# A change to a kernel

A Trainium2 kernel in raw Bass. Each change is traced through the code before it is run; then its result is given, and at the end why.

## The inputs

From the reference program:

~~~python
D_MODEL = 1024
BATCH = 1
SEQ = 2048
DEPTH = 2
GRID_W = 64
CTX_LEN = 256
HEAD_DIM = 64
N_Q_HEADS = 12
N_KV_HEADS = 4
Q_PER_KV = N_Q_HEADS // N_KV_HEADS
ATTN_W = N_Q_HEADS * HEAD_DIM
KV_W = N_KV_HEADS * HEAD_DIM
ROPE_THETA = 10000.0
ROPE_PAIRS = HEAD_DIM // 4
Q_BLOCK = 128
N_FGROUPS = 4
FGROUP_W = 64
FNET_W = N_FGROUPS * FGROUP_W
EVEN_MIX_W = ATTN_W + FNET_W
EVEN_IN_W = 2 * ATTN_W + 2 * KV_W + 2 * FNET_W
EVEN_SPLITS = [ATTN_W, 2 * ATTN_W, 2 * ATTN_W + KV_W, 2 * ATTN_W + 2 * KV_W, 2 * ATTN_W + 2 * KV_W + FNET_W]
MLSTM_HEADS = 4
MLSTM_HEAD_DIM = 256
MLSTM_W = MLSTM_HEADS * MLSTM_HEAD_DIM
CHUNK = 128
N_GATES = 4 * MLSTM_HEADS
ODD_IN_W = 5 * MLSTM_W + N_GATES
ODD_SPLITS = [MLSTM_W, 2 * MLSTM_W, 3 * MLSTM_W, 4 * MLSTM_W, 5 * MLSTM_W]
N_EVEN = (DEPTH + 1) // 2
N_ODD = DEPTH // 2
ALPHA = (2.0 * DEPTH) ** 0.25
BETA = (8.0 * DEPTH) ** -0.25
EPS = 1e-6
kernel_name = 'hybrid_gqa_fnet_mlstm_prefix_dit'
_drawn_inputs = setup_inputs
def setup_inputs(seed: int = 0) -> dict:
    key = jax.random.key(seed)
    ks = jax.random.split(key, 17)
    nrm = lambda k, shape, std: jax.random.normal(k, shape, jnp.float32) * std
    lin = jnp.linspace(3.0, 6.0, MLSTM_HEADS, dtype=jnp.float32)
    zer = jnp.zeros((MLSTM_HEADS,), jnp.float32)
    gate_base = jnp.concatenate([zer, lin, zer, lin])
    return {
        'x': nrm(ks[0], (BATCH, SEQ, D_MODEL), 1.0),
        'c': nrm(ks[1], (BATCH, D_MODEL), 1.0),
        'ctx': nrm(ks[2], (BATCH, CTX_LEN, D_MODEL), 1.0),
        'c_ctx': nrm(ks[3], (D_MODEL,), 1.0),
        'ada_w': nrm(ks[4], (DEPTH, D_MODEL, 3 * D_MODEL), 0.5 * D_MODEL ** -0.5),
        'ada_b': nrm(ks[5], (DEPTH, 3 * D_MODEL), 0.02),
        'post_ln_gain': 1.0 + nrm(ks[6], (DEPTH, D_MODEL), 0.02),
        'post_ln_bias': nrm(ks[7], (DEPTH, D_MODEL), 0.02),
        'even_w_in': nrm(ks[8], (N_EVEN, D_MODEL, EVEN_IN_W), D_MODEL ** -0.5),
        'even_q_gain': 1.0 + nrm(ks[9], (N_EVEN, HEAD_DIM), 0.02),
        'even_k_gain': 1.0 + nrm(ks[10], (N_EVEN, HEAD_DIM), 0.02),
        'even_f_gain': 1.0 + nrm(ks[11], (N_EVEN, N_FGROUPS, FGROUP_W), 0.02),
        'even_w_fmix': nrm(ks[12], (N_EVEN, N_FGROUPS, FGROUP_W, FGROUP_W), FGROUP_W ** -0.5),
        'even_w_out': nrm(ks[13], (N_EVEN, EVEN_MIX_W, D_MODEL), BETA * EVEN_MIX_W ** -0.5),
        'odd_w_in': nrm(ks[14], (N_ODD, D_MODEL, ODD_IN_W), D_MODEL ** -0.5),
        'odd_gate_bias': gate_base + nrm(ks[15], (N_ODD, N_GATES), 0.1),
        'odd_w_out': nrm(ks[16], (N_ODD, MLSTM_W, D_MODEL), BETA * MLSTM_W ** -0.5),
    }
def setup_inputs(seed=0):
    import zlib
    import numpy as np
    out = dict(_drawn_inputs(seed))
    spreads = {}
    factors = {'even_q_gain': 8.0, 'even_k_gain': 8.0, 'even_f_gain': 21.807}
    for name, (base, spread) in spreads.items():
        noise = np.random.default_rng([zlib.crc32(name.encode()), seed]).standard_normal(out[name].shape)
        drawn = base * np.exp(spread * noise) if base else spread * noise
        out[name] = __import__('jax').numpy.asarray(drawn.astype(out[name].dtype))
    for name, factor in factors.items():
        out[name] = (out[name] * factor).astype(out[name].dtype)
    return out
~~~

## The kernel

This version passes the check below. Parts that the changes do not touch are left out, as marked.

~~~python
from contextlib import ExitStack
import numpy as np
import concourse.bass as bass
from concourse import mybir
F32 = mybir.dt.float32
F32R = mybir.dt.float32r
ALU = mybir.AluOpType
ACT = mybir.ActivationFunctionType
AX = mybir.AxisListType
P = 128
D = 1024
KD = D // P
SEQ, CTX = 2048, 256
T = SEQ + CTX
NT = T // P
CT = CTX // P
LT = SEQ // P
GRID_W = 64
HD = 64
NQ, NKV = 12, 4
QPK = NQ // NKV
QW, KVW, FW = NQ * HD, NKV * HD, 256
MH, MD = 4, 256
W0_COLS = 2560
W1_COLS = 5 * D
CH = 512
# ... lines 27 to 31 left out
VW = HD
class Memory:
    def __init__(self, nc):
        self.nc, self.stack, self.all, self.sems = nc, ExitStack(), ExitStack(), []
    def sb(self, name, shape, dt=F32):
        return self.stack.enter_context(self.nc.sbuf_tensor(name, shape, dt))
    def ps(self, name, shape=(P, 512)):
        return self.stack.enter_context(self.nc.psum_tensor(name, list(shape), F32))
    def sem(self, name, count=None):
        new = [self.nc.alloc_semaphore(name if count is None else f"{name}{i}") for i in range(count or 1)]
        self.sems += new
        return new[0] if count is None else new
# ... lines 44 to 46 left out
    def end(self):
        self.stack.close()
        self.stack = ExitStack()
        if self.sems:
            self.nc.all_engine_barrier()
            self.nc.clear_and_free_semaphores(self.sems)
            self.nc.all_engine_barrier()
            self.sems = []
class Steps:
    def __init__(self, eng, sem, base=0):
        self.eng, self.sem, self.base, self.n = eng, sem, base, 0
# ... lines 58 to 68 left out
        self.wbuf, self.bias = m.sb(tag + "w", [P, nbuf, KD // 2, CH]), m.sb(tag + "bias", [1, 2, CH])
        self.rows, self.grow = m.sb(tag + "rows", [P, CH]), m.sb(tag + "grow", [2, CH])
# ... lines 71 to 74 left out
        self.row_out, self.stored, self.done = m.sem(tag + "row_out"), m.sem(tag + "stored"), m.sem(tag + "done")
    def load(self, eng, i):
        l, c, h = self.pieces[i]
        if i >= self.nbuf:
            eng.wait_ge(self.mm, i - self.nbuf + 1)
        src = self.a["ada_w"][l, h * 512:(h + 1) * 512, c * CH:(c + 1) * CH]
        eng.dma_start(self.wbuf[:, i % self.nbuf], src.rearrange("(k p) n -> p k n", p=P)).then_inc(self.ld[i % self.nbuf], 16)
        if h == 0:
            n = i // 2
            if n >= 2:
                eng.wait_ge(self.mm, 2 * n - 2)
            eng.dma_start(self.bias[:, n % 2, :], self.a["ada_b"][l:l + 1, c * CH:(c + 1) * CH]).then_inc(self.b_ld[n % 2], 16)
# ... lines 87 to 117 left out
    def store(self, act, n):
        l, c = self.chunks[n]
        if self.turns[n]:
            return
        r = n - sum(self.turns[:n])
        act.wait_ge(self.row_mm, r + 1)
        act.wait_ge(self.stored, 16 * r)
        self.nc.scalar.activation(self.grow[:], self.prow[0:2, :], ACT.Copy).then_inc(self.row_out, 1)
        act.wait_ge(self.row_out, r + 1)
        act.dma_start(self.s["gates"][l, :, (c - 4) * CH:(c - 3) * CH], self.grow[:]).then_inc(self.stored, 16)
# ... lines 128 to 135 left out
    def all_stored(self, act):
        act.wait_ge(self.stored, 16 * (len(self.chunks) - sum(self.turns)))
# ... lines 138 to 192 left out
        self.gain_ld, self.ld, self.stored = m.sem("hq_gain_ld"), m.sem("hq_ld", 3), m.sem("hq_stored")
# ... lines 194 to 200 left out
    def load(self, sp, t):
        if t >= 3:
            sp.wait_ge(self.sq_done, t - 2)
            sp.wait_ge(self.px_done, t - 2)
            sp.wait_ge(self.table_done, t - 2)
        sp.dma_start(self.x[:, t % 3, 0:QW], self.s["proj0"][t * P:(t + 1) * P, 0:QW]).then_inc(self.ld[t % 3], 16)
        sp.dma_start(self.rope[:, t % 3], self.a["rope"][t * P:(t + 1) * P]).then_inc(self.ld[t % 3], 16)
    def loaded(self, eng, t):
        eng.wait_ge(self.ld[t % 3], 32 * (t // 3) + 32)
    def store(self, sp, t):
        sp.wait_ge(self.hi_done, t + 1)
        sp.wait_ge(self.lo_done, t + 1)
        pairs = self.s["q"].rearrange("(i e) (w d) n -> e w d i n", e=2, w=2)
        for e in range(2):
            for w, part in enumerate((self.hi, self.lo)):
                sp.dma_start(pairs[e, w, :, :, t * P:(t + 1) * P],
                             part[e * HD:(e + 1) * HD].rearrange("p b i n -> p (b i) n").bitcast(F32)).then_inc(self.stored, 16)
# ... lines 218 to 228 left out
    def constants(self, dve):
        self.nc.vector.memset(self.eps[:], HD * EPS).then_inc(self.const, 1)
        self.nc.vector.memset(self.power[:], -0.5).then_inc(self.const, 1)
# ... lines 232 to 249 left out
    def sums(self, dve, t):
        dve.wait_ge(self.sq_done, t + 1)
        if t >= 2:
            dve.wait_ge(self.rs_done, t - 1)
        self.nc.vector.tensor_reduce(self.ss[:, t % 2].rearrange("p (s h) -> p s h", s=3), self.sq, AX.X, ALU.add).then_inc(self.ss_done, 1)
# ... lines 255 to 284 left out
class GateRows:
    def __init__(self, nc, m, s, cols, dec, room, tp, hf):
        self.nc, self.s, self.cols, self.dec, self.tp, self.hf = nc, s, cols, dec, tp, hf
# ... lines 288 to 307 left out
        self.end = (slice(P - 1, P), slice(0, 1))
# ... lines 309 to 314 left out
    def load(self, sp):
        for d in range(2):
            for kind, row in enumerate((8 + 4 * d, 4 * d)):
                for g in range(4):
                    src = self.s["graw"][32 * g + row:32 * g + row + MH, :].rearrange("h (c n) -> (h c) n", n=P)
                    sp.dma_start(self.parts[d][kind][:, g, :], src).then_inc(self.ld, 16)
# ... lines 321 to 372 left out
    def scans(self, dve):
        V, do = self.nc.vector, self.do
        for d in range(2):
            dve.wait_ge(self.f_sum[d], 2)
            dve.wait_ge(self.i_sum[d], 2)
            step = 1 if d == 0 else -1
# ... lines 379 to 424 left out
        for sem in self.hf:
# ... lines 426 to 432 left out
    def columns(self, dve):
        V, do, cols = self.nc.vector, self.do, self.cols
# ... lines 435 to 440 left out
def projections(nc, m, a, s, keep, layer, cols=None, dec=None):
# ... lines 442 to 444 left out
    NCH = (W0_COLS, W1_COLS)[layer] // CH
    GATED = (3, 6)[layer]
    NAR = CH if L0 else CH // 2
    steps = [(c, t) for c in range(NCH) for t in range(0 if L0 or c < 4 else CT, NT)]
# ... lines 449 to 451 left out
    K, RING, NST, NACC, PIECES, NX = len(steps), 3 if L0 else 4, 3, 3, 2, 3
# ... lines 453 to 487 left out
    out_done, out_act, stored, warm_done = m.sem(tag + "out"), m.sem(tag + "out_act"), m.sem(tag + "stored", NST), m.sem(tag + "warm_d")
# ... lines 489 to 504 left out
    with nc.Block() as block:
        @block.sync
        def _(sp):
# ... lines 508 to 515 left out
            for k, (c, t) in enumerate(steps):
# ... lines 517 to 525 left out
                if turned_q[k]:
                    row, token = c * CH - C1_Q + (k - pair_of[k]) * 2 * P, (steps[pair_of[k]][1] - CT) * P
# ... lines 528 to 691 left out
        def _(dve):
# ... lines 693 to 721 left out
            def out_of_psum(k):
# ... lines 723 to 728 left out
                st = stage[:, k % NST, :]
# ... lines 730 to 836 left out
class SecondProjection:
# ... lines 838 to 842 left out
    def __init__(self, nc, m, a, s):
        self.nc, self.a, self.s, self.stack, self.rows = nc, a, s, ExitStack(), ExitStack()
# ... lines 845 to 917 left out
    def w_add(self, eng, p, i, parts=range(4)):
# ... lines 919 to 938 left out
        if p is not None and i in self.SUMS:
# ... lines 940 to 953 left out
    def constants(self, pool):
        self.nc.gpsimd.memset(self.half[:], -0.5).then_inc(self.ready, 1)
        self.nc.gpsimd.memset(self.eps[:], EPS).then_inc(self.ready, 1)
# ... lines 957 to 977 left out
def queries_and_sums(nc, m, a, s, keep, w):
    tag, NX, RING, NH, NACC, NST = "pa_", 2, 4, 4, 3, 3
    TOK, PAIRS, LAT = w.tokens, w.pairs, w.latent
# ... lines 981 to 984 left out
    sums = m.sb(tag + "sums", [P, 2, 4, P])
# ... lines 986 to 991 left out
    hi_done, lo_done, mm_done, out_done, stored = m.sem(tag + "hi"), m.sem(tag + "lo"), m.sem(tag + "mm"), m.sem(tag + "out"), m.sem(tag + "stored", NST)
# ... lines 993 to 1006 left out
    with nc.Block() as block:
        @block.sync
        def _(sp):
# ... lines 1010 to 1012 left out
            def rows(pair):
# ... lines 1014 to 1025 left out
            def query_out(k):
                pair, step = divmod(k, 4)
                sp.wait_ge(out_done, k + 1)
                row, token = step * 2 * P, (TOK[2 * pair] - CT) * P
# ... lines 1030 to 1186 left out
        def _(pe):
# ... lines 1188 to 1205 left out
            def query_step(k):
                pair, step = divmod(k, 4)
# ... lines 1208 to 1236 left out
def seven_products(nc, m, s, keep, w, cols, dec):
# ... lines 1238 to 1255 left out
    stored = m.sem(tag + "stored", 4)
# ... lines 1257 to 1269 left out
    with nc.Block() as block:
        @block.sync
        def _(sp):
            def store(kind, u):
                p, pair = UNITS[u]
                t = w.tokens[2 * pair] + kind // 2
                width = CH // 2 if gated[u] else CH
                at = w.COLUMNS[p] + kind % 2 * width
                finished(sp, kind, u)
                sp.dma_start(s["proj1"][t * P:(t + 1) * P, at:at + width], out[:, kind, 0:width]).then_inc(stored[kind], 16)
# ... lines 1280 to 1305 left out
        def _(act):
            def load(g):
                u, i = divmod(g, 7)
                if g >= NSTG:
                    act.wait_ge(lo_done, g - NSTG + 1)
                act.dma_start(stg[:, g % NSTG].rearrange("p k n -> p (k n)"), s["hsum"][UNITS[u][1], w.ROWS[i]]).then_inc(ld[g % NSTG], 16)
# ... lines 1312 to 1369 left out
        def _(pool):
# ... lines 1371 to 1373 left out
            def gate(kind, u):
# ... lines 1375 to 1377 left out
                G.tensor_tensor(o[:, Z], o[:, Z], f[:, Z], ALU.mult).then_inc(z_done[kind], 1)
                pool.wait_ge(z_done[kind], n + 1)
                G.tensor_tensor(o[:, O], o[:, Z], f[:, O], ALU.mult).then_inc(gate_done[kind], 1)
# ... lines 1381 to 1467 left out
        def _(pe):
            for j in range(N):
                u, i = divmod(j, 7)
                p = UNITS[u][0]
                if gate_step(j) == 22:
                    gr.turned(pe, keep["ident"])
# ... lines 1474 to 1483 left out
def second_projection(nc, m, a, s, keep, cols, dec, w):
    w.weights(m)
    outer, m.stack = m.stack, ExitStack()
    queries_and_sums(nc, m, a, s, keep, w)
    m.free()
    w.rows.close()
    seven_products(nc, m, s, keep, w, cols, dec)
    m.free()
    m.stack = outer
    m.end()
# ... lines 1494 to 1497 left out
def over_turns(eng, count, before, body, after=None):
# ... lines 1499 to 1506 left out
    if after:
        after()
def tile(fn, count, n, p, v, step):
    q = (p + step) % 2
# ... lines 1511 to 1516 stand in the diff
    WIDE = C_GATE - QW
    V_AT, U_AT = C_V - QW, C_U - QW
    raw = m.sb("hd_raw", [P, NR_RAW, WIDE])
    rope = m.sb("hd_rope", [P, NR_RAW, 2, 32])
# ... lines 1521 to 1524 left out
    px = m.sb("hd_px", [P, 2, NKV, HD])
    turn = m.sb("hd_turn", [P, NKV, HD])
    rot = m.sb("hd_rot", [P, 2, NKV, 2, HD])
    un = m.sb("hd_un", [P, 2, FW])
    gk, gf = m.sb("hd_gk", [P, HD]), m.sb("hd_gf", [P, FW])
    rows = m.sb("hd_rows", [P, T // 2], F32R)
    tk = [m.ps(f"hd_tk{i}") for i in range(2)]
    gain_ld, fgain_ld, ld = m.sem("hd_gain_ld"), m.sem("hd_fgain_ld"), m.sem("hd_ld", NR_RAW)
    fixed_done, g_done, gf_done, table_done = (m.sem("hd_" + x) for x in ("fixed", "g", "gf", "table_done"))
    sq_done, eps_done, rs_done = (m.sem("hd_" + x) for x in ("sq_done", "eps_done", "rs_done"))
    px_done, turn_done, rot_done, un_done = (m.sem("hd_" + x) for x in ("px_done", "turn_done", "rot_done", "un_done"))
    tk_done, khi_done, klo_done, rows_done, row_ld = (m.sem("hd_" + x) for x in ("tk_done", "khi_done", "klo_done", "rows_done", "row_ld"))
    un_stored = m.sem("hd_un_stored", 2)
# ... lines 1538 to 1543 stand in the diff
            def load(n):
                sp.dma_start(raw[:, n % NR_RAW, :], s["proj0"][n * P:(n + 1) * P, QW:C_GATE]).then_inc(ld[n % NR_RAW], 16)
                sp.dma_start(rope[:, n % NR_RAW], a["rope"][n * P:(n + 1) * P]).then_inc(ld[n % NR_RAW], 16)
            load(0)
            sp.dma_start(mod.sel[:], a["mod_sel"]).then_inc(mod.const, 16)
            sp.dma_start(mod.sil[:], s["sil"]).then_inc(mod.const, 16)
            for n in range(NR_RAW):
# ... lines 1551 to 1557 stand in the diff
                    sp.wait_ge(un_done, NU * (n + 1))
                    sp.wait_ge(table_done, n + 1)
# ... lines 1560 to 1570 stand in the diff
            def squares(n):
                act.wait_ge(ld[n % NR_RAW], 32 * (n // NR_RAW) + 32)
                if n >= 2:
                    act.wait_ge(rs_done, n - 1)
                if n:
                    act.wait_ge(sq_done, n)
                r = raw[:, n % NR_RAW, :]
                nc.scalar.activation(vres[:, n].rearrange("p h d -> p (h d)"), r[:, V_AT:U_AT], ACT.Copy)
                for i in range(NS):
                    at = i * HD if i < NKV else U_AT + (i - NKV) * HD
                    x = nc.scalar.activation(sq[:, i, :], r[:, at:at + HD], ACT.Square, accum_out=ss[:, n % 2, i:i + 1])
                x.then_inc(sq_done, 1)
            def high_part(n):
                act.wait_ge(tk_done, n + 1)
                nc.scalar.activation(kres[:, 0:NKV, n * P:(n + 1) * P], four(tk[n % 2]), ACT.Copy).then_inc(khi_done, 1)
            act.dma_start(gk[:], a["qk_gain"][:, QW:QW + HD].broadcast_to([P, HD])).then_inc(gain_ld, 16)
            act.dma_start(gf[:], a["f_gain"].broadcast_to([P, FW])).then_inc(fgain_ld, 16)
            squares(0)
            for n in range(NT):
                if n + 1 < NT:
                    squares(n + 1)
                if n:
# ... lines 1593 to 1601 stand in the diff
            def tables(n):
                pool.wait_ge(ld[n % NR_RAW], 32 * (n // NR_RAW) + 32)
                if n >= 2:
                    pool.wait_ge(px_done, n - 1)
                nc.gpsimd.tensor_tensor(table[:, n % 2].rearrange("p c (i d) -> p c i d", i=2), rope[:, n % NR_RAW].unsqueeze(2).broadcast_to([P, 2, 2, 32]),
                                        gk[:].rearrange("p (i d) -> p i d", i=2).unsqueeze(1).broadcast_to([P, 2, 2, 32]), ALU.mult).then_inc(table_done, 1)
# ... lines 1608 to 1620 left out
            pool.wait_ge(g_done, 1)
            tables(0)
            norms(0)
            for n in range(NT):
                if n + 1 < NT:
# ... lines 1626 to 1631 stand in the diff
        def _(dve):
# ... lines 1633 to 1638 stand in the diff
            def products(n):
                p = n % 2
                dve.wait_ge(table_done, n + 1)
                if n:
                    dve.wait_ge(turn_done, 2 * n)
                x = raw[:, n % NR_RAW, 0:KVW].rearrange("p (h d) -> p h d", d=HD)
                V.tensor_tensor(px[:], x.unsqueeze(1).broadcast_to([P, 2, NKV, HD]),
                                table[:, p].unsqueeze(2).broadcast_to([P, 2, NKV, HD]), ALU.mult).then_inc(px_done, 1)
# ... lines 1647 to 1652 left out
            def scaled(n):
# ... lines 1654 to 1658 left out
                V.tensor_tensor(rot[:, p], turn[:].unsqueeze(2).broadcast_to([P, NKV, 2, HD]),
                                rs[:, p, 0:NKV].unsqueeze(2).unsqueeze(3).broadcast_to([P, NKV, 2, HD]), ALU.mult).then_inc(rot_done, 1)
            def normal(n):
# ... lines 1662 to 1664 left out
                for i in range(NU):
                    V.scalar_tensor_tensor(un[:, p, i * HD:(i + 1) * HD], raw[:, n % NR_RAW, U_AT + i * HD:U_AT + (i + 1) * HD],
                                           rs[:, p, NKV + i:NKV + i + 1], gf[:, i * HD:(i + 1) * HD], ALU.mult, ALU.mult).then_inc(un_done, 1)
            def low_part(n):
                dve.wait_ge(khi_done, n + 1)
                V.tensor_tensor(kres[0:HD, NKV:2 * NKV, n * P:(n + 1) * P], four(tk[n % 2])[0:HD],
                                kres[0:HD, 0:NKV, n * P:(n + 1) * P].bitcast(F32), ALU.subtract).then_inc(klo_done, 1)
            dve.wait_ge(gain_ld, 16)
            V.tensor_scalar(gk[:], gk[:], float(HD) ** 0.5, None, ALU.mult).then_inc(g_done, 1)
# ... lines 1674 to 1676 left out
            V.tensor_scalar(gf[:], gf[:], float(HD) ** 0.5, None, ALU.mult).then_inc(gf_done, 1)
            dve.wait_ge(gf_done, 1)
            for n in range(NT):
                if n:
                    products(n)
                    turned(n)
                scaled(n)
# ... lines 1684 to 1690 stand in the diff
            for n in range(NT):
                p = n % 2
                pe.wait_ge(rot_done, n + 1)
                if n >= 2:
                    pe.wait_ge(klo_done, n - 1)
                    pe.wait_ge(khi_done, n - 1)
# ... lines 1697 to 1708 stand in the diff
    LAT = NP > 1
    TOTAL = NKV * NB
    RING, QB = 6, 2 if LAT else TOTAL
    U = 3 if LAT else 1
# ... lines 1713 to 1719 left out
    qa, qb = m.sb(tag + "qa", [P, QB, W], F32R), m.sb(tag + "qb", [P, QB, W], F32R)
    qx = m.sb(tag + "qx", [P, QB, W], F32R) if LAT else qa
    e = m.sb(tag + "e", [P, RING, 2, W])
    mx = m.sb(tag + "mx", [P, NX])
    negm = m.sb(tag + "negm", [P, QB, nq], F32R)
    acc_d, acc_p = m.sb(tag + "acc_d", [P, 2, W]), m.sb(tag + "acc_p", [P, 2, W])
    asum, ot = m.sb(tag + "asum", [P, 2, W]), m.sb(tag + "ot", [P, 2, W])
    rden = m.sb(tag + "rden", [P, nq])
    NO = 2 if LAT else TOTAL
    o = m.sb(tag + "o", [P, NO, nq, HD])
    fold, ones = m.sb(tag + "fold", [P, P]), m.sb(tag + "ones", [P, 1])
    st = [m.ps(tag + f"st{i}", (P, 2, 512)) for i in range(2)]
    slots = [m.ps(tag + f"sx{i}") for i in range(3)]
    acc = m.ps(tag + "acc")
    fo = slots[2]
    NSX = 3 if LAT else 2
    assert not LAT or (NX + 1) % NSX == 0 and NX % NSX == 2
    fold_ld, ones_done, zero_done = m.sem(tag + "fold_ld"), m.sem(tag + "ones"), m.sem(tag + "zero")
    x_ld, q_ld, row_ld = (m.sem(tag + x, QB) for x in ("x_ld", "q_ld", "row_ld"))
    sx_mm, sx_max, negm_done = m.sem(tag + "sx_mm"), m.sem(tag + "sx_max"), m.sem(tag + "negm")
    st_mm, e_done, pv_mm = m.sem(tag + "st_mm"), m.sem(tag + "e"), m.sem(tag + "pv_mm")
    add_d, add_p, comb_done, asum_done = (m.sem(tag + x) for x in ("add_d", "add_p", "comb", "asum"))
    ot_done, fold_mm, rden_done, o_done = (m.sem(tag + x) for x in ("ot", "fold_mm", "rden", "o"))
    stored = m.sem(tag + "stored", 2)
    fixed = lambda n: isinstance(n, int)
    def over_blocks(eng, body):
# ... lines 1746 to 1750 left out
        for g in range(NKV):
# ... lines 1752 to 1760 left out
    use = lambda n, v: (v if LAT else 0)
    pair = lambda p, j: (NP * p + j) % RING
    prev_p = lambda p, back: (p - back) % 2 if LAT else p - back
    with nc.Block() as block:
        @block.sync
        def _(sp):
            sp.dma_start(fold[:], a["fold"]).then_inc(fold_ld, 16)
            def load_x(n, p):
                h = n // nb
                cols = bass.ds((q0 + (n % nb) * nq) * P, W)
                sp.dma_start(qx[:, p, :].bitcast(F32), s["q"][bass.ds(h, 1), :, cols].rearrange("h p n -> p (h n)")).then_inc(x_ld[p], 16)
            def load(n, p):
                h = n // nb
                cols = bass.ds((q0 + (n % nb) * nq) * P, W)
                sp.dma_start(qa[:, p, :].bitcast(F32), s["q"][bass.ds(h, 1), :, cols].rearrange("h p n -> p (h n)")).then_inc(q_ld[p], 16)
                sp.dma_start(qb[0:HD, p, :].bitcast(F32), s["q"][bass.ds(h, 1), 0:HD, cols].rearrange("h p n -> p (h n)")).then_inc(q_ld[p], 16)
            def row(n, p):
                sp.wait_ge(negm_done, n + 1)
                if fixed(n) and n == 0:
                    sp.wait_ge(zero_done, 1)
                for i in range(nq):
                    sp.dma_start(qb[HD:HD + 1, p, i * P:(i + 1) * P].bitcast(F32), negm[:, p, i:i + 1].bitcast(F32)).then_inc(row_ld[p], 16)
            def store(n, p):
                sp.wait_ge(o_done, n + 1)
                h = n // nb
                rows = bass.ds((q0 + (n % nb) * nq) * P, W)
                sp.dma_start(s["attn"][rows, bass.ds(h * HD, HD)].rearrange("(t p) d -> p t d", p=P), o[:, p % NO]).then_inc(stored[p % 2], 16)
            for n in range(QB):
                if LAT:
                    load_x(n, n)
                load(n, n)
            if LAT:
                row(0, 0)
            def body(g, n, p, v, nxt):
                more = LAT and not (fixed(n) and n + 2 >= TOTAL)
                if more:
                    sp.wait_ge(sx_mm, (n + 1) * NX)
# ... lines 1798 to 1802 left out
                if more:
                    sp.wait_ge(st_mm, (n + 1) * NP)
# ... lines 1805 to 1810 left out
        def _(act):
            def weights(n, p, j):
                k = n * NP + j
                act.wait_ge(st_mm, k + 1)
                if not (fixed(k) and k < RING):
                    act.wait_ge(pv_mm, k - RING + 1)
                    if not LAT:
                        act.wait_ge(asum_done, k - RING + 1)
# ... lines 1819 to 1824 left out
                nc.scalar.activation(e[:, pair(p, j), :, :], st[(NP * p + j) % 2][:, :, 0:W], ACT.Exp).then_inc(e_done, 1)
            def out(n, p):
                act.wait_ge(pv_mm, (n + 1) * NP)
                if not (fixed(n) and n < 2):
                    act.wait_ge(fold_mm, n - 1)
                nc.scalar.activation(ot[:, p % 2, :], acc[:, 0:W], ACT.Copy).then_inc(ot_done, 1)
# ... lines 1831 to 1838 left out
        def _(pool):
            nc.gpsimd.memset(ones[:], 1.0).then_inc(ones_done, 1)
            def sums(n, p):
                pool.wait_ge(e_done, n * NP + 6)
                if not (fixed(n) and n == 0):
                    pool.wait_ge(asum_done, n)
                nc.gpsimd.tensor_tensor(acc_p[:], e[:, pair(p, 2)], e[:, pair(p, 5)], ALU.add).then_inc(add_p, 1)
                for i, j in enumerate(IN_POOL[2:]):
                    pool.wait_ge(e_done, n * NP + j + 1)
# ... lines 1848 to 1853 left out
                if not (fixed(n) and n < 2):
                    pool.wait_ge(fold_mm, n - 1)
                nc.gpsimd.tensor_tensor(asum[:, p % 2, :], acc_p[:, 0, :], acc_p[:, 1, :], ALU.add).then_inc(asum_done, 1)
# ... lines 1857 to 1860 left out
            else:
                pool.wait_ge(zero_done, 1)
                for n in range(TOTAL):
                    pool.wait_ge(negm_done, n + 1)
                    for i in range(nq):
                        pool.dma_start(qb[HD:HD + 1, n, i * P:(i + 1) * P].bitcast(F32), negm[:, n, i:i + 1].bitcast(F32)).then_inc(row_ld[n], 16)
        @block.vector
        def _(dve):
# ... lines 1869 to 1875 left out
            def bias(n, p, v):
                dve.wait_ge(sx_max, (n + 1) * NX)
                if not (fixed(n) and n < QB):
                    dve.wait_ge(row_ld[p], v * (16 * nq))
                V.tensor_reduce(negm[:, p, :], mx[:].rearrange("p (s c) -> p s c", s=nq), AX.X, ALU.max, negate=True).then_inc(negm_done, 1)
# ... lines 1881 to 1889 left out
            def norm(n, p, v):
                dve.wait_ge(fold_mm, n + 1)
                V.reciprocal(rden[:], fo[:, 0:nq * (HD + 1)].rearrange("p (s d) -> p s d", s=nq)[:, :, HD]).then_inc(rden_done, 1)
                dve.wait_ge(rden_done, n + 1)
                if LAT and not (fixed(n) and n < 2):
                    dve.wait_ge(stored[p % 2], v * 16)
                V.tensor_tensor(o[:, p % NO], fo[:, 0:nq * (HD + 1)].rearrange("p (s d) -> p s d", s=nq)[:, :, 0:HD],
                                rden[:].unsqueeze(2).broadcast_to([P, nq, HD]), ALU.mult).then_inc(o_done, 1)
# ... lines 1898 to 1930 left out
        def _(pe):
            mm = nc.tensor.matmul
            def high_scores(n, p, v, g, x):
                if x == 0:
                    pe.wait_ge(x_ld[p], (v + 1) * 16) if LAT else pe.wait_ge(q_ld[p], 32)
                if not (fixed(n) and n == 0 and x < NSX):
                    pe.wait_ge(sx_max, n * NX + (min(x - 1, 0) if LAT and x < NSX else x + 1 - NSX))
                if LAT and x == 2 and not (fixed(n) and n < 3):
                    pe.wait_ge(o_done, n - 2)
                lo, width = spans[x % NS]
                i = x // NS
                mm(slots[x % NSX][:, 0:width], qx[:, p, i * P:(i + 1) * P], kres[:, g, lo:lo + width], start=True, stop=True).then_inc(sx_mm, 1)
            def scores(g, n, p, v, j):
# ... lines 1944 to 1950 left out
                for t in range(2):
                    keys = slice((2 * j + t) * P, (2 * j + t + 1) * P)
# ... lines 1953 to 1955 left out
            def values(g, n, p, j):
                pe.wait_ge(e_done, n * NP + j + 1)
                if j == 0 and not (fixed(n) and n == 0):
                    pe.wait_ge(ot_done, n)
                for t in range(2):
                    y = mm(acc[t * HD:(t + 1) * HD, 0:W], vres[:, 2 * j + t, g, :], e[:, pair(p, j), t, :], start=(j == 0), stop=(j == NP - 1))
                y.then_inc(pv_mm, 1)
            def folded(n, p):
# ... lines 1964 to 1969 left out
                for i in range(nq):
                    at, cols = i * (HD + 1), slice(i * P, (i + 1) * P)
# ... lines 1972 to 2018 left out
class OutWeights:
    def __init__(self, nc, m, layer, w, depth):
        tag = f"ow{layer}_"
        self.nc, self.w, self.tag, self.depth = nc, w, tag, depth
        self.whi, self.wlo = m.sb(tag + "whi", [P, KD, D], F32R), m.sb(tag + "wlo", [P, KD, D], F32R)
        self.wst = m.sb(tag + "wst", [P, depth, D])
    def signals(self, m):
        self.ld, self.hi, self.lo = m.sem(self.tag + "ld", self.depth), m.sem(self.tag + "hi"), m.sem(self.tag + "lo")
    def load(self, eng, k):
        if k >= self.depth:
            eng.wait_ge(self.lo, k - self.depth + 1)
        eng.dma_start(self.wst[:, k % self.depth], self.w[k * P:(k + 1) * P, :]).then_inc(self.ld[k % self.depth], 16)
# ... lines 2031 to 2036 left out
def fourier(nc, m, a, s, keep, out_weights):
    jobs = ((0, CT, "dft_ctx"), (CT, LT, "dft_lat"))
    H, Q = LT // 2, LT // 4
# ... lines 2040 to 2050 left out
    pg, py, po = m.ps("fo_pg"), [m.ps(f"fo_py{i}") for i in range(2)], [m.ps(f"fo_po{i}") for i in range(2)]
# ... lines 2052 to 2054 left out
    y_mm, y_out, back_out, o_mm, o_out, stored = m.sem("fo_y_mm"), m.sem("fo_y_out"), m.sem("fo_back_out"), m.sem("fo_o_mm"), m.sem("fo_o_out"), m.sem("fo_stored", NO)
    out_weights.signals(m)
    sums = [(0, 0, H + 1), (0, 1, H + 2)] + [(1, r, r) for r in (0, 8, 4, 2, 6, 1, 3, 5, 7)]
# ... lines 2058 to 2062 left out
    with nc.Block() as block:
        @block.sync
        def _(sp):
# ... lines 2066 to 2073 left out
            for n, (y, flip) in enumerate(outs):
# ... lines 2075 to 2077 left out
                rows = s["four"][0:CTX] if j == 0 else s["four"][CTX:T]
# ... lines 2079 to 2181 left out
        def _(pe):
# ... lines 2183 to 2203 left out
            for y, (j, r, slot) in enumerate(sums):
# ... lines 2205 to 2214 left out
                for h in range(2):
                    cols = slice(h * P, (h + 1) * P)
# ... lines 2217 to 2228 left out
def mixer_out(nc, m, a, s, keep, layer, out, out_weights, following=None):
# ... lines 2230 to 2251 left out
    nrm_done, fin_done, stored, ready, h_sum = m.sem(tag + "nrm"), m.sem(tag + "fin"), m.sem(tag + "stored", 2), m.sem(tag + "ready"), m.sem(tag + "hsum")
    acc_out = m.sem(tag + "acc_out")
    first = lambda n: isinstance(n, int) and n == 0
    with nc.Block() as block:
        @block.sync
        def _(sp):
            def constants():
                for i in range(2 if L0 else 1):
                    sp.dma_start(gate[:, i, :], s["gates"][layer, i:i + 1, :].broadcast_to([P, D])).then_inc(const, 16)
                sp.dma_start(gain[:], a["post_gain"][layer:layer + 1].broadcast_to([P, D])).then_inc(const, 16)
                sp.dma_start(beta[:], a["post_bias"][layer:layer + 1].broadcast_to([P, D])).then_inc(const, 16)
            def inputs(n, p, v):
                sp.wait_ge(y_done[p], v)
                rows = bass.ds((n + t0) * P, P)
# ... lines 2266 to 2305 left out
        def _(pool):
# ... lines 2307 to 2309 left out
            def post(n, p, v):
# ... lines 2311 to 2318 left out
                rows = out[bass.ds(n * P, P), :]
# ... lines 2320 to 2338 left out
        def _(dve):
            K = 3
            def sums(n, p, v):
# ... lines 2342 to 2356 left out
            def norm(n, p, v):
                c = Steps(dve, chain, n * K + 2)
                dve.wait_ge(rstd_done, n + 1)
                c.did(nc.vector.tensor_scalar(r[:], r[:], mv[:, 0:1], rstd[:], ALU.subtract, ALU.mult))
                c.wait()
                dve.wait_ge(stored[p], 16 * v)
                nc.vector.tensor_tensor(fin[:, p, :], r[:], gain[:], ALU.mult).then_inc(nrm_done, 1)
                assert c.n + 2 == K
# ... lines 2365 to 2413 left out
def mlstm(nc, m, a, s, keep, cols, dec, out_weights):
# ... lines 2415 to 2434 left out
    dw_done, sw_done, in_mm, st_mm, up_mm, vw_done = (m.sem("ml_" + x) for x in ("dw_d", "sw_d", "in", "st", "up", "vw_d"))
    inter_done, total_done, den_done, h_done, up_done = (m.sem("ml_" + x) for x in ("inter_d", "total_d", "den_d", "h_d", "up_d"))
    zeroed = m.sem("ml_zeroed")
    stored = [m.sem(f"ml_stored{i}") for i in range(RING)]
# ... lines 2439 to 2444 left out
    before = [sum(fresh[:u]) for u in range(NU + 1)]
    bank = lambda u: 0 if u <= NU // 2 else u % 2
# ... lines 2447 to 2449 left out
    with nc.Block() as block:
        @block.sync
        def _(sp):
            sp.dma_start(mask[:], a["mask"].rearrange("d p n -> p d n")).then_inc(const, 16)
            sp.wait_ge(ready, 2)
            def load(d, p, c, latent):
                rows = slice(c * P, (c + 1) * P)
                sp.dma_start(kb[:, d, p, :], s["proj1"][rows, C1_K:C1_K + D]).then_inc(ld[d][p], 16)
                if latent:
                    tokens = slice((c - CT) * P, (c - CT + 1) * P)
                    sp.dma_start(qt[:, d, p], s["qt"][:, tokens].rearrange("(k p) n -> p k n", p=P)).then_inc(ld[d][p], 16)
                    sp.dma_start(bound[:, d, p], s["mrow"][d * MH:(d + 1) * MH, rows].unsqueeze(0).broadcast_to([P, MH, P])).then_inc(ld[d][p], 16)
                sp.dma_start(vb[:, d, p, :, 0:MD], s["proj1"][rows, C1_V:C1_V + D].rearrange("p (h n) -> p h n", n=MD)).then_inc(ld[d][p], 16)
# ... lines 2463 to 2472 left out
        def _(pool):
# ... lines 2474 to 2484 left out
            def store(g):
                v, p, d = groups[g]
                pool.wait_ge(h_done, (g + 1) * MH)
                rows = chunk(v, p, d) - CT
                pool.dma_start(s["h"][d, rows * P:(rows + 1) * P, :], h[:, g % RING, :]).then_inc(stored[g % RING], 16)
# ... lines 2490 to 2597 left out
        def _(pe):
# ... lines 2599 to 2618 left out
            def scores(u):
                v, p, d, hh, c = units[u]
                if not fresh[u]:
                    return
                pe.wait_ge(tr_out, u + 1)
                if before[u] >= 2:
                    pe.wait_ge(sc_out, before[u] - 1)
                for k in range(2):
                    x = mm(psc[u % 2][:, 0:P], kt[:, u % 3, k, :], qt[:, d, p, 2 * hh + k, :], start=(k == 0), stop=(k == 1))
                x.then_inc(sc_mm, 1)
            def outputs(u):
# ... lines 2630 to 2642 left out
                x.then_inc(st_mm, 1)
# ... lines 2644 to 2646 left out
            for u in range(NU):
                if u + 1 < NU:
                    turned(u + 1)
                scores(u)
# ... lines 2651 to 2655 left out
def laid_out(x, c, ctx, c_ctx, ada_w, ada_b, post_ln_gain, post_ln_bias, even_w_in, even_q_gain, even_k_gain,
# ... lines 2657 to 2659 left out
    a["c_cols"] = np.stack([c[0].reshape(KD, P).T, c_ctx.reshape(KD, P).T], -1)
# ... lines 2661 to 2666 left out
    a["qk_gain"] = np.concatenate([even_q_gain] * NQ + [even_k_gain] * NKV, 1)
# ... lines 2668 to 2681 left out
    for kind, row in ((0, 0), (1, 8), (2, 4), (3, 12)):
        wg[:, row:row + MH] = w[:, 5 * D + kind * MH:5 * D + (kind + 1) * MH]
        gb[row:row + MH, 0] = odd_gate_bias[0, kind * MH:(kind + 1) * MH]
    a["w_gate"], a["gate_bias"] = wg, gb
    return {n: np.ascontiguousarray(np.asarray(v)) for n, v in a.items()}
def tables():
    t = {"ident": np.eye(P)}
    t["mod_sel"] = np.concatenate([np.tile(np.eye(32)[:, 0:2], (4, 1)), np.eye(P)[:, 0:1] * (np.arange(32) < 2)], 1)
    t["fold"] = np.concatenate([np.concatenate([np.eye(HD)] * 2), np.zeros((P, P - HD))], 1)
# ... lines 2691 to 2694 left out
    rope = np.zeros((T, 2, 32))
# ... lines 2696 to 2709 left out
def program(nc, a, out):
    m = Memory(nc)
    dram = lambda name, shape: nc.dram_tensor(name, list(shape), F32, kind="Internal").ap()
    s = {
        "gates": dram("s_gates", (2, 2, D)),
        "sil": dram("s_sil", (P, KD, 32)),
        "proj0": dram("s_proj0", (T, W0_COLS)),
        "un": dram("s_un", (T, FW)),
        "q": dram("s_q", (NQ, P, T)),
        "attn": dram("s_attn", (T, QW)),
        "four": dram("s_four", (T, FW)),
        "x1": dram("s_x1", (T, D)),
        "hsum": dram("s_hsum", (NT // 2, 7, P, CH)),
        "proj1": dram("s_proj1", (T, 4 * D)),
        "qt": dram("s_qt", (D, SEQ)),
        "graw": dram("s_graw", (P, T)),
        "mrow": dram("s_mrow", (2 * MH, T)),
# ... lines 2727 to 2729 left out
    keep = {}
    for name, shape in (("mod", [P, 2, 2, NT, KD]), ("ident", [P, P])):
        keep[name] = m.all.enter_context(nc.sbuf_tensor("keep_" + name, shape, F32))
    modulation(nc, m, a, s, keep)
    projections(nc, m, a, s, keep, 0)
    kres, vres = m.sb("kres", [P, 2 * NKV, T], F32R), m.sb("vres", [P, NT, NKV, VW])
# ... lines 2736 to 2743 stand in the diff
    out_weights = OutWeights(nc, m, 0, a["w_out0"], 2)
    weights_stack, m.stack = m.stack, ExitStack()
    fourier(nc, m, a, s, keep, out_weights)
    m.end()
    second = SecondProjection(nc, m, a, s)
    mixer_out(nc, m, a, s, keep, 0, s["x1"], out_weights, second)
    weights_stack.close()
    cols, dec = m.sb("cols", [P, 2, 4, MH, NT]), m.sb("dec", [P, 2 * MH * NT])
    scan_stack, m.stack = m.stack, ExitStack()
    second_projection(nc, m, a, s, keep, cols, dec, second)
    out_weights = OutWeights(nc, m, 1, a["w_out1"], 1)
    weights_stack, m.stack = m.stack, ExitStack()
    mlstm(nc, m, a, s, keep, cols, dec, out_weights)
    m.end()
    mixer_out(nc, m, a, s, keep, 1, out[0], out_weights)
# ... lines 2759 to 2772 left out
~~~

## The check

Each version is built for the chip and then run in the instruction-level simulator with its race detector on. The run must end, and the outputs must be finite and agree with the reference within bounds. A version can fail by a data race, a semaphore race, a deadlock, NaN or inf, wrong values, a read of memory that it has not written, or a refusal by the build. The simulator fills memory that was never written with NaN and refuses most reads of bytes that still belong to an earlier tile. The race detector takes semaphore waits and drains, with what follows from them, as order. Queue order serves between TensorE's matmuls and transposes, except in the row-tile case below; on another engine it does not order a compute instruction's write after an earlier compute instruction's read, whatever the distance. It also counts as data races, when nothing orders them, two engines on one PSUM bank and 32-partition quadrant, reads included; two matmuls from different row tiles of one tiling mode into one bank and quadrant; and two Pool instructions in which different Q7 cores both read or both write the same 16 partitions, the cores being counted from each operand's start partition. A wait on an engine's compute instruction covers its earlier compute instructions. Most reads of SBUF or PSUM bytes last written under another tensor's name are refused, padding included.

## Change 1, to the kernel above

~~~diff
--- before.py
+++ after.py
@@ -1511,6 +1511,102 @@
     w = v + (p + step - q) // 2
     if not isinstance(n, int) or 0 <= n + step < count:
         fn(n + step, q, w)
+class ContextAttention:
+    def __init__(self, nc, m, a, s, kres, vres):
+        self.nc, self.a, self.s, self.kres, self.vres = nc, a, s, kres, vres
+        self.W = W = CT * P
+        self.qa, self.qb = m.sb("ca_qa", [P, NQ, W], F32R), m.sb("ca_qb", [P, NQ, W], F32R)
+        self.negm = m.sb("ca_negm", [P, NQ, CT], F32R)
+        self.e, self.asum, self.ot = m.sb("ca_e", [P, 2, CT, W]), m.sb("ca_asum", [P, 2, W]), m.sb("ca_ot", [P, 2, W])
+        self.rden, self.o = m.sb("ca_rden", [P, 2, CT]), m.sb("ca_o", [P, NQ, CT, HD])
+        self.fold, self.ones = m.sb("ca_fold", [P, P]), m.sb("ca_ones", [P, 1])
+        self.sx, self.st, self.res = m.ps("ca_sx", (P, CT, W)), m.ps("ca_st", (P, CT, W)), m.ps("ca_res")
+        self.fo = self.res[:, W:W + CT * (HD + 1)].rearrange("p (s d) -> p s d", s=CT)
+        self.q_ld, self.fold_ld, self.row_ld, self.stored = m.sem("ca_q_ld", NKV), m.sem("ca_fold_ld"), m.sem("ca_row_ld", NQ), m.sem("ca_stored")
+        self.fixed, self.sx_mm, self.negm_done, self.st_mm, self.e_done = (m.sem("ca_" + x) for x in ("fixed", "sx_mm", "negm", "st_mm", "e"))
+        self.pv_mm, self.asum_done, self.ot_done, self.fold_mm = (m.sem("ca_" + x) for x in ("pv_mm", "asum", "ot", "fold_mm"))
+        self.rden_done, self.o_done = m.sem("ca_rden"), m.sem("ca_o_done")
+    def load(self, sp, g):
+        mine = slice(QPK * g, QPK * (g + 1))
+        if g == 0:
+            sp.dma_start(self.fold[:], self.a["fold"]).then_inc(self.fold_ld, 16)
+        sp.dma_start(self.qa[:, mine, :].bitcast(F32), self.s["q"][mine, :, 0:self.W].rearrange("h p n -> p h n")).then_inc(self.q_ld[g], 16)
+        sp.dma_start(self.qb[0:HD, mine, :].bitcast(F32), self.s["q"][mine, 0:HD, 0:self.W].rearrange("h p n -> p h n")).then_inc(self.q_ld[g], 16)
+    def constants(self, dve):
+        self.nc.vector.memset(self.qb[HD:P].bitcast(F32), 0.0).then_inc(self.fixed, 1)
+        self.nc.vector.memset(self.ones[:], 1.0).then_inc(self.fixed, 1)
+    def high_scores(self, pe, n):
+        pe.wait_ge(self.q_ld[n // QPK], 32)
+        if n:
+            pe.wait_ge(self.negm_done, n)
+        for i in range(CT):
+            x = self.nc.tensor.matmul(self.sx[:, i, :], self.qa[:, n, i * P:(i + 1) * P], self.kres[:, n // QPK, 0:self.W], start=True, stop=True)
+        x.then_inc(self.sx_mm, 1)
+    def bias(self, dve, n):
+        dve.wait_ge(self.sx_mm, n + 1)
+        self.nc.vector.tensor_reduce(self.negm[:, n, :], self.sx[:], AX.X, ALU.max, negate=True).then_inc(self.negm_done, 1)
+    def row(self, pool, n):
+        pool.wait_ge(self.negm_done, n + 1)
+        if n == 0:
+            pool.wait_ge(self.fixed, 1)
+        for i in range(CT):
+            pool.dma_start(self.qb[HD:HD + 1, n, i * P:(i + 1) * P].bitcast(F32), self.negm[:, n, i:i + 1].bitcast(F32)).then_inc(self.row_ld[n], 16)
+    def scores(self, pe, n):
+        g = n // QPK
+        pe.wait_ge(self.row_ld[n], 16 * CT)
+        if n:
+            pe.wait_ge(self.e_done, n)
+        for t in range(CT):
+            keys = slice(t * P, (t + 1) * P)
+            self.nc.tensor.matmul(self.st[:, t, :], self.kres[:, g, keys], self.qa[:, n, :], start=True, stop=False)
+            x = self.nc.tensor.matmul(self.st[:, t, :], self.kres[:, NKV + g, keys], self.qb[:, n, :], start=False, stop=True)
+        x.then_inc(self.st_mm, 1)
+    def exponentials(self, act, n):
+        act.wait_ge(self.st_mm, n + 1)
+        if n >= 2:
+            act.wait_ge(self.pv_mm, n - 1)
+            act.wait_ge(self.asum_done, n - 1)
+        self.nc.scalar.activation(self.e[:, n % 2], self.st[:], ACT.Exp).then_inc(self.e_done, 1)
+    def values(self, pe, n):
+        pe.wait_ge(self.e_done, n + 1)
+        if n:
+            pe.wait_ge(self.ot_done, n)
+        for t in range(CT):
+            x = self.nc.tensor.matmul(self.res[t * HD:(t + 1) * HD, 0:self.W], self.vres[:, t, n // QPK, :], self.e[:, n % 2, t, :], start=True, stop=True)
+        x.then_inc(self.pv_mm, 1)
+    def sums(self, dve, n):
+        dve.wait_ge(self.e_done, n + 1)
+        if n >= 2:
+            dve.wait_ge(self.fold_mm, n - 1)
+        self.nc.vector.tensor_tensor(self.asum[:, n % 2, :], self.e[:, n % 2, 0, :], self.e[:, n % 2, 1, :], ALU.add).then_inc(self.asum_done, 1)
+    def out(self, act, n):
+        act.wait_ge(self.pv_mm, n + 1)
+        if n >= 2:
+            act.wait_ge(self.fold_mm, n - 1)
+        self.nc.scalar.activation(self.ot[:, n % 2, :], self.res[:, 0:self.W], ACT.Copy).then_inc(self.ot_done, 1)
+    def folded(self, pe, n):
+        if n == 0:
+            pe.wait_ge(self.fold_ld, 16)
+            pe.wait_ge(self.fixed, 2)
+        else:
+            pe.wait_ge(self.o_done, n)
+        pe.wait_ge(self.ot_done, n + 1)
+        pe.wait_ge(self.asum_done, n + 1)
+        for i in range(CT):
+            cols = slice(i * P, (i + 1) * P)
+            self.nc.tensor.matmul(self.fo[:, i, 0:HD], self.ot[:, n % 2, cols], self.fold[:, 0:HD], start=True, stop=True)
+            x = self.nc.tensor.matmul(self.fo[:, i, HD:HD + 1], self.asum[:, n % 2, cols], self.ones[:], start=True, stop=True)
+        x.then_inc(self.fold_mm, 1)
+    def norm(self, dve, n):
+        dve.wait_ge(self.fold_mm, n + 1)
+        self.nc.vector.reciprocal(self.rden[:, n % 2, :], self.fo[:, :, HD]).then_inc(self.rden_done, 1)
+        dve.wait_ge(self.rden_done, n + 1)
+        self.nc.vector.tensor_tensor(self.o[:, n], self.fo[:, :, 0:HD], self.rden[:, n % 2, :].unsqueeze(2).broadcast_to([P, CT, HD]), ALU.mult).then_inc(self.o_done, 1)
+    def store(self, pool, n):
+        pool.wait_ge(self.o_done, n + 1)
+        pool.dma_start(self.s["attn"][0:self.W, n * HD:(n + 1) * HD].rearrange("(t p) d -> p t d", p=P), self.o[:, n]).then_inc(self.stored, 16)
+    def all_stored(self, pool):
+        pool.wait_ge(self.stored, 16 * NQ)
 def heads(nc, m, a, s, keep, kres, vres):
     NU, NR_RAW = FW // HD, 4
     NS = NKV + NU
@@ -1538,6 +1634,12 @@
     mod = Modulation(nc, m, "hm_", a, s, [(0, 4), (0, 5)] + [(1, c) for c in range(6)], 4, 1)
     PIECES = len(mod.pieces)
     four = lambda t: t[:].rearrange("p (h n) -> p h n", n=P)
+    ca = ContextAttention(nc, m, a, s, kres, vres)
+    END = NQ + 7
+    def blocks(eng, n, *steps):
+        for step, lag in steps:
+            if 0 <= n - lag < NQ:
+                step(eng, n - lag)
     with nc.Block() as block:
         @block.sync
         def _(sp):
@@ -1551,7 +1653,15 @@
                 if n:
                     load(n)
                 mod.load(sp, n)
+            ca.load(sp, 0)
             for n in range(NT):
+                if 0 < n < NKV:
+                    ca.load(sp, n)
+                if n == 3:
+                    sp.wait_ge(rows_done, 2)
+                    for h in range(NKV):
+                        for i in range(2):
+                            sp.dma_start(kres[HD:P, NKV + h, i * (T // 2):(i + 1) * (T // 2)].bitcast(F32), rows[0:HD].bitcast(F32)).then_inc(row_ld, 16)
                 if n + NR_RAW < NT:
                     sp.wait_ge(sq_done, n + 1)
                     sp.wait_ge(px_done, n + 1)
@@ -1560,11 +1670,6 @@
                     load(n + NR_RAW)
                 if n + NR_RAW < PIECES:
                     mod.load(sp, n + NR_RAW)
-                if n == 4:
-                    sp.wait_ge(rows_done, 2)
-                    for h in range(NKV):
-                        for i in range(2):
-                            sp.dma_start(kres[HD:P, NKV + h, i * (T // 2):(i + 1) * (T // 2)].bitcast(F32), rows[0:HD].bitcast(F32)).then_inc(row_ld, 16)
             sp.wait_ge(row_ld, 32 * NKV)
         @block.scalar
         def _(act):
@@ -1593,9 +1698,12 @@
                     high_part(n - 1)
                 if n >= 2 and n % 2 == 0:
                     mod.collect(act, n // 2 - 1)
+                blocks(act, n, (ca.exponentials, 5), (ca.out, 6))
                 if n >= 3 and n % 2:
                     mod.store(act, n // 2 - 1)
             high_part(NT - 1)
+            for n in range(NT, END):
+                blocks(act, n, (ca.exponentials, 5), (ca.out, 6))
             mod.all_stored(act)
         @block.gpsimd
         def _(pool):
@@ -1626,6 +1734,10 @@
                     tables(n + 1)
                     norms(n + 1)
                 store_un(n)
+                blocks(pool, n, (ca.row, 3), (ca.store, 8))
+            for n in range(NT, END + 1):
+                blocks(pool, n, (ca.row, 3), (ca.store, 8))
+            ca.all_stored(pool)
             for p in range(2):
                 pool.wait_ge(un_stored[p], 16 * (NT // 2))
         @block.vector
@@ -1633,6 +1745,7 @@
             V = nc.vector
             V.memset(eps[:], HD * EPS).then_inc(fixed_done, 1)
             V.memset(half[:], -0.5).then_inc(fixed_done, 1)
+            ca.constants(dve)
             V.memset(rows[:].bitcast(F32), 0.0).then_inc(rows_done, 1)
             dve.wait_ge(rows_done, 1)
             V.memset(rows[0:1].bitcast(F32), 1.0).then_inc(rows_done, 1)
@@ -1684,7 +1797,10 @@
                 normal(n)
                 if n:
                     low_part(n - 1)
+                blocks(dve, n, (ca.bias, 3), (ca.sums, 6), (ca.norm, 7))
             low_part(NT - 1)
+            for n in range(NT, END):
+                blocks(dve, n, (ca.bias, 3), (ca.sums, 6), (ca.norm, 7))
             mod.spread(dve, keep, 1)
         @block.tensor
         def _(pe):
@@ -1697,12 +1813,17 @@
                 for i in range(NKV):
                     tr = nc.tensor.transpose(four(tk[p])[:, i, :], rot[:, p, i].rearrange("p e d -> p (e d)"), keep["ident"][:])
                 tr.then_inc(tk_done, 1)
+                if n == 5:
+                    pe.wait_ge(row_ld, 32 * NKV)
+                blocks(pe, n, (ca.high_scores, 3), (ca.scores, 5), (ca.values, 6), (ca.folded, 7))
                 if n == 0:
                     pe.wait_ge(mod.const, 32)
                 if n < PIECES:
                     mod.products(pe, n)
                 if n >= 2 and n % 2 == 0:
                     mod.fold(pe, n // 2 - 1)
+            for n in range(NT, END):
+                blocks(pe, n, (ca.high_scores, 3), (ca.scores, 5), (ca.values, 6), (ca.folded, 7))
 def attention(nc, m, a, s, keep, kres, vres, tag, q0, nq, nb, nk):
     W = nq * P
     NP, NB = nk // 2, QPK * nb
@@ -2736,8 +2857,6 @@
     attention_stack, m.stack = m.stack, ExitStack()
     heads(nc, m, a, s, keep, kres, vres)
     m.end()
-    attention(nc, m, a, s, keep, kres, vres, "ac_", 0, CT, 1, CT)
-    m.end()
     attention(nc, m, a, s, keep, kres, vres, "al_", CT, 4, LT // 4, NT)
     m.end()
     attention_stack.close()
~~~

### Trace

1. The diff, hunk by hunk.
- Hunk 1 adds `ContextAttention`: SBUF `ca_qa`, `ca_qb`, `ca_negm`, `ca_e`, `ca_asum`, `ca_ot`, `ca_rden`, `ca_o`, `ca_fold`, `ca_ones`; PSUM `ca_sx`, `ca_st`, `ca_res`, with `fo` a view inside `res`; new semaphores.
- Hunk 2 builds `ca`, sets `END = 19`, defines `blocks`.
- Hunks 3 and 4 add `ca.load` on SP and move the `kres[HD:P, NKV + h]` row DMAs from n == 4 to the top of n == 3.
- Hunk 5, ACT: `exponentials` lag 5, `out` lag 6.
- Hunk 6, Pool: `row` lag 3, `store` lag 8.
- Hunks 7 and 8, DVE: `constants`; `bias` 3, `sums` 6, `norm` 7.
- Hunk 9, PE: `row_ld` wait at n == 5; `high_scores` 3, `scores` 5, `values` 6, `folded` 7.
- Hunk 10 removes the `"ac_"` attention call and its `m.end()`.

2. PSUM layout. W = 256, CT = 2. `sx` and `st` are [128, 2, 256] fp32, 2 KiB, one bank each. `res` is one bank. `values` writes `res[t*64:(t+1)*64, 0:256]`, all four quadrants over the two t. `fo` is columns 256 to 385 of the same bank, on all 128 partitions. With `tk` that makes five banks; the PSUM allocations of `Modulation` are left out, so the total cannot be formed.

3. Who touches the `res` bank? PE writes in `values` and `folded`, ACT reads columns 0:256 in `out`, DVE reads `fo` in `norm`. The Trainium skill, PSUM — Partial Sum Buffer, states that two different engines on one bank and quadrant collide even at disjoint columns, and reads against reads too. Every cross-engine pair therefore needs a wait chain.

4. PE program by step. Step 6: `high_scores(3)`, `scores(1)`, `values(0)`. Step 7: `high_scores(4)`, `scores(2)`, `values(1)`, `folded(0)`. Step 8: `high_scores(5)`, `scores(3)`, `values(2)`, `folded(1)`.
ACT: step 6 `exponentials(1)`, `out(0)`; step 7 `exponentials(2)`, `out(1)`. DVE: step 7 `bias(4)`, `sums(1)`, `norm(0)`; step 8 `bias(5)`, `sums(2)`, `norm(1)`.

5. Is `out(1)` ordered with `folded(0)`? `out(1)` waits `pv_mm >= 2`, met by `values(1)`. Its other wait is under `if n >= 2`, so it is skipped. `folded(0)` is the next PE work after `values(1)` and waits `fold_ld`, `fixed >= 2`, `ot_done >= 1`, `asum_done >= 1`. `ot_done >= 1` is `out(0)`, not `out(1)`. ACT's earlier waits in step 7 are `st_mm >= 3`, `pv_mm >= 1`, `asum_done >= 1`, `tk_done >= 7`; each names PE work issued before `folded(0)`. `mod.collect` runs on even steps only, and at step 6 it can depend only on PE work of step 6 or before. So ACT reads `res[:, 0:256]` while PE writes `res[:, 256:386]`, same bank, same quadrants, with no chain in either direction. Both become ready on the same event, the end of `values(1)`. This is a PSUM bank conflict.

6. Middle and last trips. `out(5)` waits `pv_mm >= 6` and `fold_mm >= 4`, which is `folded(3)`. `folded(4)` follows `values(5)` on PE and waits only `ot_done >= 5`, which is `out(4)`. The pair `out(5)` and `folded(4)` is open. `out(11)` waits `fold_mm >= 10`, `folded(9)`; `folded(10)` is open against it. The conflict repeats for n = 1 to 11.

7. DVE against the others on the same bank. `norm(0)` waits `fold_mm >= 1` and reads `fo`. `out(1)` on ACT has no link to `rden_done` or `o_done`, so this read pair is open too. `values(2)` waits `e_done >= 3` and `ot_done >= 2`. PE's step 8 waits on DVE are `rot_done >= 9`, `klo_done >= 7` and `negm_done >= 5`. `scaled(8)` comes after `norm(0)` in DVE's program, and a wait on an engine's compute instruction covers its earlier compute instructions, so `rot_done >= 9` closes `values(2)` against `norm(0)`. In the tail step 18 there is no `rot_done` wait, but `values` ends at step 17.

8. The `sx` bank. `high_scores(n)` waits `negm_done >= n`, `bias(n)` waits `sx_mm >= n + 1`; strict alternation. It reads `kres[:, g, 0:256]`, written by `high_part(0)` and `high_part(1)`. At PE step 3 the waits are `khi_done >= 2`, `klo_done >= 2`, which cover both tiles.

9. The `st` bank. `scores(n)` waits `e_done >= n`; `exponentials(n)` waits `st_mm >= n + 1`. Two groups share the bank in sequence: t = 0 finishes its start/stop pair before the `start=True` of t = 1 clears bits, and the data stays. `kres[HD:P, NKV + g]` comes from eight DMAs, 128 counts; `pe.wait_ge(row_ld, 32 * NKV)` is 128 and sits before `scores(0)` at step 5. `kres[0:HD, NKV + g]` is covered by `klo_done`.

10. `qb`. Partitions 0:64 come from `load`, waited in `high_scores` as `q_ld >= 32`, two steps before `scores` on PE. Partitions 64:128 are set by the first memset; `row(0)` waits `fixed >= 1`. DVE increments `fixed` twice in order, and the first belongs to that memset. `row_ld[n]` gets two DMAs, 32, equal to `16 * CT`. `s["q"]` is not written in the printed part of `heads`; `store` of the `hq_` class writes it, and its caller is left out.

11. `vres[:, 0:2]` is written in `squares(0)` and `squares(1)` on ACT, earlier than `exponentials(0)`, so the wait `e_done >= 1` in `values(0)` covers it. The `e`, `ot`, `asum` slots: `exponentials(2)` waits `pv_mm >= 1` and `asum_done >= 1`; `out(2)` and `sums(2)` wait `fold_mm >= 1`. Each names the reader of the slot two trips back. `rden` slot 0 is rewritten in `norm(2)` after `fold_mm >= 3`, and `folded(2)` waited `o_done >= 2`.

12. Deadlock. PE step 3 needs `rot_done >= 4` and `q_ld[0]`, issued before the SP loop. DVE `bias(0)` at step 3 follows `scaled(3)` and needs `sx_mm >= 1`, which PE step 3 gives. `q_ld[1]` is issued at SP n == 1, needed at PE step 6. `folded(0)` needs `out(0)` and `sums(0)`, both step 6. `norm(11)` is step 18 < END, `store(11)` is step 19 < END + 1. Every wait of `ContextAttention` points to the same or an earlier step, in a consistent direction.

13. Space and the removed block. New SBUF per partition: 12288 × 2 + 96 + 4096 + 2048 × 2 + 16 + 6144 + 512 + 4 = 39540 bytes, beside `kres` 73728 and `vres` 18432; other allocations are left out. The removed call carried its own semaphores; `all_stored` waits 192 before `m.end()`.

14. Weighing. The unordered pair on the `res` bank, `folded(0)` on PE against `out(1)` on ACT, has no wait chain on any schedule and arises at step 7, then every step. A refusal for PSUM or SBUF space would come earlier, but rests on lines left out. The forecast is a data race, a PSUM bank conflict in `ca_res`.

Verdict before the run: it fails with a data race (chance of passing: 4 in 100).

### Result

The version failed with a data race.

~~~text
PsumBankConflict: PSUM bank conflict (core 0): Activation READ(ca_res) and the earlier PE WRITE(ca_res) both use PSUM bank 7, partitions 0-31, and nothing orders them: the earlier instruction is PE instruction #2564 and engine Activation is only synchronized with PE instructions through #2560.
Prior Instruction I-6848 :  PE Matmult out=[dt.float32@ca_res_set+385:[[512, 128], [1, 1]]] in=[dt.float32@ca_ones_set:[[1, 128], [1, 1]], dt.float32@ca_asum_set+128:[[512, 128], [1, 128]]] start_tensor_calc=True stop_tensor_calc=True tile_size=(128, 128) tile_position=(0, 0)  update:S[ca_fold_mm]++1
Current Instruction I-5754 : ACT Activation wait:S[ca_pv_mm]>=2 out=[dt.float32@ca_ot_set+256:[[512, 128], [1, 256]]] in=[dt.float32@ca_res_set:[[512, 128], [1, 256]], 0, 1, 0] func=ActivationFunctionType.Copy  update:S[ca_ot]++1
~~~

## Trying a fix

Step 5 found this fault: the ACT read waiting `ca_pv_mm` >= 2 is `out(1)`, and PE #2564, writing `ca_res` column 385, is the last matmul of `folded(0)`; Activation is synchronized only through #2560. `out(n)` needs `norm(n - 1)` finished, which also closes step 7's read pair.

~~~diff
--- before.py
+++ after.py
@@ -1582,6 +1582,6 @@
     def out(self, act, n):
         act.wait_ge(self.pv_mm, n + 1)
-        if n >= 2:
-            act.wait_ge(self.fold_mm, n - 1)
+        if n:
+            act.wait_ge(self.o_done, n)
         self.nc.scalar.activation(self.ot[:, n % 2, :], self.res[:, 0:self.W], ACT.Copy).then_inc(self.ot_done, 1)
     def folded(self, pe, n):
~~~

`o_done >= n` puts `folded(n - 1)` and `norm(n - 1)` before `out(n)`; `ot_done` then holds back `values(n + 1)` and `folded(n)`. The old `fold_mm` wait for the `ot` slot is implied. No count or space changes. The new risk is a cycle, but `folded(n - 1)` and `norm(n - 1)` need only `out(n - 1)` and earlier ACT work. Left-out `Modulation` waits, or a fault hidden by the first, remain the main doubt. Chance of passing: 88 in 100.

The patched version passed the check.

The run confirms that `o_done >= n` cures the fault; the patched version was not run on a chip. It gives up the overlap of `out(n)` with `folded(n - 1)` and `norm(n - 1)`, which the shared bank forbids. `folded(n)` waiting `ot_done >= min(n + 2, NQ)` is another place for the order; that version was not run. "need only `out(n - 1)` and earlier ACT work": `norm(n - 1)` also follows `low_part(n + 5)`, which needs `high_part(n + 5)`, issued before `out(n)`.

## Why change 1 failed

The Trainium skill, PSUM — Partial Sum Buffer, gives the rule: two engines may not use one bank and quadrant unordered, even at disjoint columns. In `attention`, `fo = slots[2]` and `acc` were separate banks.

A chip would be harmed where the accesses overlap (not run): that page reports status 1004 and mostly wrong data for a colliding reader, and the end of `values(1)` can release both.

The trace in hindsight. Step 5 decided it and named the reported pair.

Step 5, "each names PE work": `asum_done >= 1` is DVE's `sums(0)`; it gives no order to `folded(0)` either. The list also omits the waits of `squares(8)`, which are `ld[0] >= 96`, `rs_done >= 7` and `sq_done >= 8`; by the message they do not order ACT after `folded(0)`. Step 6, "waits only `ot_done >= 5`": `folded(4)` also waits `o_done >= 4` and `asum_done >= 5`; the pair stays open in the printed lines. Step 7, "PE's step 8 waits on DVE": `folded(1)` also waits `o_done >= 1` and `asum_done >= 2`; these come after `values(2)`, so the argument from `rot_done >= 9` stands.

Step 5's claim about `mod.collect` rested on left-out lines; the message confirms that it does not order ACT after `folded(0)`. The space doubts of steps 2, 13 and 14 are settled: the build accepted the kernel. Step 7's second fault, `norm(0)` against `out(1)`, is not shown by any run; the patched version orders that pair by the same `o_done` wait.

To carry over. When a change places a second result in free columns of a PSUM tile, list every engine that touches that bank and check each cross-engine pair that shares a quadrant for a wait chain, within one pipeline step and between steps. Disjoint columns give no protection, and a wait on the trip two back does not cover the neighbouring trip.
